# A change to a kernel

A Trainium2 kernel in raw Bass. Each change is traced through the code before it is run; then its result is given, and at the end why.

## The inputs

From the reference program:

~~~python
D_MODEL = 2048
BATCH = 1
SEQ = 256
DEPTH = 1
DEC_BATCH = 8
DEC_SEQ = 4
PAST_LEN = 2048
PAGE_SIZE = 128
MIX_A = D_MODEL // 2
MIX_B = D_MODEL - MIX_A
A_HEAD = 64
A_HEADS = MIX_A // A_HEAD
A_DECAY_RANK = 64
A_ICL_RANK = 64
A_GATE_RANK = 128
A_GN_EPS = A_HEAD * 1e-5
B_HEADS = 4
B_DV = MIX_B // B_HEADS
B_DQK = B_DV // 2
B_CONV = 4
B_CHUNK = 64
PEER_HEADS = 8
PEER_NKEYS = 128
PEER_NEXP = PEER_NKEYS * PEER_NKEYS
PEER_DKEY = 256
PEER_TOPK = 16
PEER_BLOCK = 128
NORM_EPS = 1e-6
A_SHIFT_COLS = 3 * MIX_A + A_DECAY_RANK + A_ICL_RANK + A_GATE_RANK
B_QK_COLS = 2 * B_HEADS * B_DQK
B_REST_COLS = 2 * MIX_B + 2 * B_HEADS
N_IN = A_SHIFT_COLS + B_QK_COLS + B_REST_COLS
A_SPLITS = (MIX_A, 2 * MIX_A, 3 * MIX_A, 3 * MIX_A + A_DECAY_RANK, 3 * MIX_A + A_DECAY_RANK + A_ICL_RANK)
B_SPLITS = (MIX_B, 2 * MIX_B, 2 * MIX_B + B_HEADS)
kernel_name = 'hybrid_rwkv7_mlstm_peer_step'
~~~

The reference program's inputs, by name, type and shape:

~~~text
x_prompt: float32 [1, 256, 2048]
x_sample: float32 [8, 4, 2048]
c_prompt: float32 [1, 2048]
c_sample: float32 [8, 2048]
state_rwkv_shift: float32 [1, 8, 3328]
state_rwkv_wkv: float32 [1, 8, 16, 64, 64]
state_mlstm_conv: float32 [1, 8, 3, 1024]
state_mlstm_C: float32 [1, 8, 4, 128, 256]
state_mlstm_n: float32 [1, 8, 4, 128]
state_mlstm_m: float32 [1, 8, 4]
w_ada: float32 [1, 2048, 12288]
b_ada: float32 [1, 12288]
norm_mix_g: float32 [1, 2048]
w_in: float32 [1, 2048, 6408]
a_mu: float32 [1, 3328]
a_w0: float32 [1, 1024]
a_w2: float32 [1, 64, 1024]
a_a0: float32 [1, 1024]
a_a2: float32 [1, 64, 1024]
a_g2: float32 [1, 128, 1024]
a_kk: float32 [1, 1024]
a_ka: float32 [1, 1024]
a_rk: float32 [1, 16, 64]
a_lnw: float32 [1, 1024]
a_lnb: float32 [1, 1024]
b_conv_w: float32 [1, 4, 1024]
b_conv_b: float32 [1, 1024]
b_ig_bias: float32 [1, 4]
b_fg_bias: float32 [1, 4]
b_norm_g: float32 [1, 1024]
w_out: float32 [1, 2048, 2048]
norm_ffn_g: float32 [1, 2048]
peer_wq: float32 [1, 2048, 2048]
peer_keys: float32 [1, 2, 8, 128, 128]
peer_u: float32 [1, 16384, 2048]
peer_v: float32 [1, 16384, 2048]
w_ada_final: float32 [2048, 4096]
b_ada_final: float32 [4096]
norm_final_g: float32 [2048]
~~~

## The kernel

This version passes the check below. Parts that the changes do not touch are left out, as marked.

~~~python
import math
from contextlib import ExitStack
import numpy as np
import concourse.bass as bass
from concourse import mybir
F32 = mybir.dt.float32
F32R = mybir.dt.float32r
U32 = mybir.dt.uint32
ALU = mybir.AluOpType
ACT = mybir.ActivationFunctionType
AX = mybir.AxisListType
P = 128
D = 2048
KT = D // P
TP, NB, TS = 256, 8, 4
SM = NB * TS
N = TP + SM
NS = NB + 1
MIX = D // 2
MT = MIX // P
AH, AHD = 16, 64
SHIFT = 3 * MIX + 256
AT = SHIFT // P
BH, DQK, DV = 4, 128, 256
CONV = 4
L = 64
# ... lines 27 to 29 left out
PH, NK, TOPK = 8, 128, 16
NEG = -3.0e38
def columns(sizes):
    at, out = 0, {}
# ... lines 34 to 38 left out
LEVELS = 6
# ... lines 40 to 46 left out
ARENA = 53208
RING_SLOTS = 4
M_CST0 = 0
M_MODS = M_CST0 + CST0_N
# ... lines 51 to 54 left out
M_SILC = M_CST1 + (CST1_N + 7) // 8 * 8
AUX, AUX_N = columns([("n0", NB * BH), ("m0", NB), ("conv", MT * NB * 3), ("shift", AT * NB), ("wg", KT * 36),
                      ("w2", MIX), ("a2", MIX), ("g2", MIX)])
M_AUX = M_SILC + KT * 32
M_ADAS = M_AUX + (AUX_N + 7) // 8 * 8
M_YMIX = M_ADAS + D
M_H = M_YMIX + KT * N
M_Q = M_H + KT * N
QUARTER = NK // 4
# ... lines 64 to 66 left out
M_ACTS = M_H2HI + KT * N
M_VACT = M_ACTS + 2 * QUARTER * N
M_PICKT = M_VACT + 8 * N
M_X1 = 45200
M_HOT = M_X1 + KT * N
# ... lines 72 to 75 left out
M_SMALL = M_HOT
# ... lines 77 to 84 left out
        at, n = cols[name]
# ... lines 86 to 115 left out
    at, n = CST1["sel"]
# ... lines 117 to 133 left out
    def link(self, ins):
        self.n = self.n + 1
        ins.then_inc(self.sem, 1)
        self.eng.wait_ge(self.sem, self.n)
def build(nc, T):
    ctx = ExitStack()
    with ctx:
        kept = ctx.enter_context(nc.sbuf_tensor("kept", [P, M_BASE], F32))
        staged = ctx.enter_context(nc.sbuf_tensor("staged", [P, ARENA - M_BASE], F32))
        ps = [ctx.enter_context(nc.psum_tensor(f"bank{i}", [P, 512], F32)) for i in range(8)]
        sems = {}
        def S(name):
            if name not in sems:
                sems[name] = ctx.enter_context(nc.semaphore(name))
            return sems[name]
        def words(at, *dims, rows=P, first=0):
            mem, at = (kept, at) if at < M_BASE else (staged, at - M_BASE)
            v = mem[first:first + rows, at:at + math.prod(dims)]
            if len(dims) > 1:
                names = "abcd"[:len(dims)]
                v = v.rearrange(f"p ({' '.join(names)}) -> p {' '.join(names)}", **dict(zip(names[1:], dims[1:])))
            return v
# ... lines 156 to 164 left out
        def over(v, axis, n):
            v = v.unsqueeze(axis)
            return v.broadcast_to([n if i == axis else d for i, d in enumerate(v.shape)])
        ident, ones, iota = cst0("ident"), cst0("ones"), cst0("iota")
        blk = cst1("blk")
        mods = words(M_MODS, 8, KT, NS)
        SH_A, SC_A, G_A, SH_C, SC_C, G_C, SH_F, SC_F = range(8)
# ... lines 172 to 227 left out
        za = ARENA - (2 * MT + 2) * N
# ... lines 229 to 234 left out
        b0 = M_Q + 2 * MT * N
# ... lines 236 to 246 left out
        HW = AH * AHD
        G = words(m1, AH, 5, L)
        m2 = m1 + 5 * AH * L
# ... lines 250 to 272 left out
        assert s0 + 1024 <= m2
        vm, SAm = words(m2, 4, NB, AHD), words(m2 + 2 * HW, 4, NB, AHD)
        G_s = words(M_AUX + AUX["a2"][0], 2, 2, 2, 2 * SM)
        Ti_s, Tt_s, X_s, mk_s = (words(M_AUX + AUX["a2"][0] + 4 * HS + e * HS, 4, SM) for e in range(4))
        SA_s = words(M_AUX + AUX["w2"][0], 4, AHD)
        Yt = words(M_AUX + AUX["w2"][0] + 256, 2, 2, AHD)
        h2 = words(M_H2, KT, N)
# ... lines 280 to 297 stand in the diff
        sc = words(m4, 3, GR, NK)
        rest = words(m4 + 3 * GR * NK, GR, NK)
        eq = words(m4 + 3 * GR * NK, PH * TOPK, TOPK)
        assert 4 * GR * NK <= QUARTER * N
        top = words(M_SMALL, GR, TOPK)
        topi = words(M_SMALL + 256, GR, TOPK)
        topf = words(M_SMALL + 512, GR, TOPK)
        posi = words(M_SMALL + 768, PH, TOPK)
        part = words(M_SMALL + 256, 2, PH, TOPK)
        partf = words(M_SMALL, 2, PH, TOPK)
        psum8 = words(M_SMALL + 896, 3, 2, PH)
# ... lines 309 to 323 left out
        base = nc.lookup_mloc(kept).addr
        assert nc.lookup_mloc(staged).addr == base + 4 * M_BASE
        def parts(name, at, *dims):
            t = nc.alloc_sbuf_tensor_at(name, [P, math.prod(dims)], F32R, offset=base + 4 * at)[:, :]
            if len(dims) > 1:
                names = "abcd"[:len(dims)]
                t = t.rearrange(f"p ({' '.join(names)}) -> p {' '.join(names)}", **dict(zip(names[1:], dims[1:])))
            return t
        ring_lo = parts("ring_lo", M_RING, RING_SLOTS, D)
        hi_front = [parts("hi_front0", q5, D), parts("hi_front1", M_ADAS, D)]
        hi_peer = parts("hi_peer", M_HI2, 2, D)
        h_hi, h_lo = parts("h_hi", q5 + D, KT, N), parts("h_lo", M_H, KT, N)
        assert q5 + D + KT * N <= za
        early = [words(q5 + D + KT * N + b * D, D) for b in range(2)]
        assert (q5 + D + KT * N) % 8 == 0 and q5 + D + KT * N + 2 * D <= za + MT * N
# ... lines 339 to 346 stand in the diff
            names = " ".join("xyz"[:len(v.shape) - 2])
            return v[..., TP:N].rearrange(f"p {names} (b t) -> p {names} b t", t=TS)
        ADA_TILES, Z_TILES = KT, 2 * AT - 2
        n_ada0 = 0
        n_z = n_ada0 + 2 * ADA_TILES
        n_ada1 = n_z + 50
        n_wo = n_ada1 + 4 * ADA_TILES
        n_q = n_wo + KT
        n_p = n_q + KT
        SEG = QUARTER
        segments = [("u", 0), ("u", 1), ("v", 0), ("u", 2), ("v", 1), ("u", 3), ("v", 2), ("v", 3)]
        n_end = n_p + len(segments) * SEG
        landed = [S(f"slot{i}_landed") for i in range(RING_SLOTS)]
        used = S("weights_used")
        def arrived(eng, n, i=0):
            eng.wait_ge(landed[n % RING_SLOTS], (i + (n // RING_SLOTS + 1)) * 16)
        def dense_index(n):
            return n - n_z if n < n_ada1 else n - n_wo + 50
        def acts_split_n(n):
            s = (n - n_p) // SEG
            return SEG * sum(what == "v" for what, _ in segments[:s]) + (n - n_p) % SEG
        def hi_slot(n):
            return hi_front[n % 2] if n < n_ada1 else hi_out[n % 2] if n < n_q else hi_peer[:, n % 2]
# ... lines 370 to 389 stand in the diff
        SPREAD_BANKS, GATE_BANKS, OUT_BANKS = (2, 3), (0, 1), (2, 3)
        STATE_BANKS = ((0, 1, 4, 5), (4, 5, 6, 7))
        x1_sum = ps[4]
        def y_at(kt):
            return (kt + MT) % KT
        def head_rows(f, n=8):
            return slice(64 + 32 * (f // 4), 64 + 32 * (f // 4) + n)
        PART = [slice(64 * e, 64 * e + 64) for e in range(2)]
        QUAD = [slice(32 * e, 32 * e + 32) for e in range(4)]
# ... lines 399 to 402 left out
        def t_sums(it, level, q, e):
            last = level == LEVELS - 1
# ... lines 405 to 426 left out
        def _(sp):
            def load(n, src, i=0, wait=True):
                if wait:
                    sp.wait_ge(used, i * RING_SLOTS + (n - RING_SLOTS + 1))
                sp.dma_start(ring[n % RING_SLOTS], src).then_inc(landed[n % RING_SLOTS], 16)
            def ada(j):
                part = ada_order[j]
                w, at = (T["w_ada"], part * D) if part < 6 else (T["w_adaf"], (part - 6) * D)
                for b in range(4):
                    for q in range(4):
                        n = ada_tile(j, b) + q
                        src = w[q * 512:(q + 1) * 512, at + b * 512:at + (b + 1) * 512]
                        if n >= RING_SLOTS:
                            sp.wait_ge(used, n - RING_SLOTS + 1)
                        sp.dma_start(ring[n % RING_SLOTS].rearrange("p (k c) -> p k c", k=4),
                                     src.rearrange("(k p) c -> p k c", p=P)).then_inc(landed[n % RING_SLOTS], 16)
            def tiles(n, src, count, at=0):
                with sp.Fori(0, count // RING_SLOTS) as i:
                    for j in range(RING_SLOTS):
                        load(n + j, src[bass.ds(i * RING_SLOTS + (at + j), 1)].rearrange("o p c -> (o p) c"), i)
            def load_gates(q, i, slot):
                sp.wait_ge(S("gates_applied"), i * 2 + (8 * (q - 1) + slot + 1))
                at = bass.ds(i * (2 * CHUNK * QUARTER) + slot * CHUNK * QUARTER, CHUNK * QUARTER)
                sp.dma_start(gates_in[slot], gates_dram[q - 1][:, at]).then_inc(S(f"gates_in{slot}"), 16)
# ... lines 451 to 453 left out
            def load_early(q, body, i=0):
                at = G_A * D + body * 512
                cols = slice(at, at + 512) if isinstance(i, int) else bass.ds(i * 512 + at, 512)
                if q >= 2 or body or not isinstance(i, int):
                    sp.wait_ge(S("early_used"), i * 4 + (4 * body + q - 1))
# ... lines 459 to 487 left out
            def load_out(j, i):
                load(n_wo + j, T["w_out"][bass.ds(i * RING_SLOTS + j, 1)].rearrange("o p c -> (o p) c"), i)
            with sp.Fori(0, 1) as i:
                for j in range(RING_SLOTS):
                    load_out(j, i)
            sp.wait_ge(S("wkv_sum"), 2)
            sp.dma_start(x1[:, 0:X_FRONT], T["x"][:, 0:X_FRONT]).then_inc(S("x_front"), 16)
# ... lines 495 to 505 stand in the diff
                if s == 3:
                    for slot in range(2):
                        sp.wait_ge(S(f"gates_stored{slot}"), 16 * (2 * GATE_BODIES + 1))
                if what == "u" and q < 2:
                    tiles(n0, T["peer_u"], SEG, q * QUARTER)
                elif what == "u":
                    with sp.Fori(0, SEG // 8) as i:
                        for j in range(8):
                            load(n0 + j, T["peer_u"][bass.ds(i * 8 + (q * QUARTER + j), 1)].rearrange("o p c -> (o p) c"),
# ... lines 515 to 517 left out
                else:
                    for half in range(2):
                        with sp.Fori(0, SEG // 16) as i:
                            for j in range(8):
# ... lines 522 to 524 left out
                                sp.wait_ge(used, i * 8 + (n - RING_SLOTS + 1))
                                sp.dma_start(ring[n % RING_SLOTS].rearrange("p (b d) -> p b d", b=2),
                                             src.rearrange("b a d -> a b d")).then_inc(landed[n % RING_SLOTS], 16)
                                if s == 6 and j % 4 == 3:
                                    load_gates(3, half * 2 + i, j // 4)
            sp.wait_ge(S("y_done"), 1)
            for b in range(4):
                sp.wait_ge(S("y_done_act"), sum(kt < 4 * b + 4 for kt in YN_ACT))
                sp.wait_ge(S("y_done_pool"), sum(kt < 4 * b + 4 for kt in YN_POOL))
                sp.dma_start(T["y"][:, 4 * b:4 * b + 4], yn[:, 4 * b:4 * b + 4]).then_inc(S("y_stored"), 16)
            sp.wait_ge(S("y_stored"), 64)
        @block.gpsimd
        def _(pool):
            for name, count in (("z_free", 2), ("zq_free", 2), ("zx_free", 2), ("out_free", 2), ("q_free", 2),
                                ("hot_done", 3), ("gelu_done", 4), ("gates_copied", 3), ("gates_stored0", 16),
                                ("gates_stored1", 16), ("g_mul", 3), ("x1_squared", 1), ("gates_applied", 2)):
                pool.sem_inc(S(name), count)
# ... lines 542 to 545 left out
            def lo(n, i=0):
                for at, c in enumerate(half_order(n)):
                    cols = slice(c * D // 2, (c + 1) * D // 2)
                    pool.wait_ge(S("hi_ready"), i * 8 + (2 * dense_index(n) + at + 1))
                    pool.tensor_tensor(ring_lo[:, n % RING_SLOTS, cols], ring[n % RING_SLOTS][:, cols],
                                       hi_slot(n)[:, cols].bitcast(F32), ALU.subtract).then_inc(S("lo_ready"), 1)
            def lo_tiles(n, count):
                with pool.Fori(0, count // RING_SLOTS) as i:
                    for j in range(RING_SLOTS):
                        lo(n + j, i)
# ... lines 556 to 558 left out
            pool.wait_ge(used, n_z + 50)
# ... lines 560 to 600 left out
            pool.wait_ge(S("masked_ready"), MASKS + 2)
            pool.wait_ge(S("tok_done"), GRAMS + 2)
            pool.tensor_tensor(vm, over(vtok_s2, 2, NB), over(over(cst1("seq"), 1, 4), 3, AHD), ALU.mult).then_inc(S("vm_ready"), 1)
            pool.wait_ge(S("rk_taken"), MT)
            pool.tensor_tensor(kf, kf, vf, ALU.mult).then_inc(S("bonus_ready"), 1)
            pool.wait_ge(S("state_step"), CH)
# ... lines 607 to 633 stand in the diff
            for at, kt in enumerate(LATE_SUMS):
                pool.wait_ge(S("squares"), 1 + KT + kt + 1)
                if at:
                    pool.wait_ge(S("late_sum"), at)
                pool.tensor_tensor(ysq[:, 0], ysq[:, 0], ysq[:, kt], ALU.add).then_inc(S("late_sum"), 1)
            pool.wait_ge(S("final_step"), 4)
            pool.tensor_tensor(yn[:, :, TP:N], yn[:, :, TP:N], over(xs3, 1, KT), ALU.mult).then_inc(S("final_step"), 1)
            pool.wait_ge(S("final_step"), 5)
            pool.tensor_tensor(samp(yn), samp(yn), over(mods[:, SH_F, :, 1:], 3, TS), ALU.add).then_inc(S("y_done"), 1)
            for kt in YN_POOL:
                pool.wait_ge(S("xn_ready"), KT + kt + 1)
# ... lines 645 to 647 left out
        def _(pe):
            def matmul(out, lhsT, rhs, start=True, stop=True):
                return pe.matmul(out, lhsT, rhs, start=start, stop=stop)
            def turn(out, in_):
                return pe.transpose(out, in_, ident[0:in_.shape[0], 0:in_.shape[0]])
            def norm_sum(sq, first, bank, parts, step=0):
                for kt in range(parts):
                    if kt == 0 or step:
                        pe.wait_ge(S("squares"), first + kt * step)
                    mm = matmul(ps[bank][:, 0:N], ones, sq[:, kt, :], kt == 0, kt == parts - 1)
                mm.then_inc(S("square_sum"), 1)
# ... lines 659 to 665 left out
            def ada_step(j, quarter, q):
# ... lines 667 to 679 left out
                mm.then_inc(used, 1)
# ... lines 681 to 695 left out
                mm.then_inc(S("early_used"), 1)
            def early_turn(i):
                pe.wait_ge(S("ada_copied"), i + 9)
                matmul(ps[7][:, bass.ds(i * (4 * NS), 4 * NS)], early_row, cst1("fold")).then_inc(S("ada_turned"), 1)
            def ada_more(count):
# ... lines 701 to 719 stand in the diff
                    elif split and kt % SPLITS[split][0] == 0:
                        pe.wait_ge(S("act_split"), SPLIT_BASE[split] + SPLITS[split][1] * (kt // SPLITS[split][0] + 1))
# ... lines 722 to 728 stand in the diff
                w = P if b < 2 else SM
                for q in range(3):
                    mm = turn(ps[4 + b][:, q * P:q * P + w], pick[0:w, b, q, :])
                mm.then_inc(S("picks_turned"), 1)
            pe.wait_ge(S("inputs_ready"), 1)
# ... lines 734 to 743 left out
            def gate_part(b):
                pe.wait_ge(S("act_split"), SPLIT_BASE["h"] + 5 * (b + 1))
# ... lines 746 to 822 left out
            def update(h, u, bank):
                pe.wait_ge(S("upd_used"), h * NS + (u - 3 if u >= 4 else 0))
                matmul(ps[bank][:, 0:DV], kwm[QUAD[u % 4], u // 4, :], vtok_s[QUAD[u % 4], h, 0:DV]).then_inc(S("upd_ready"), 1)
# ... lines 826 to 1139 left out
            def gate(i):
                f = HEAD_ORDER[i]
                if i >= 2:
                    pe.wait_ge(S("act_split"), SPLIT_BASE["y"] + 1 + i - 1)
                matmul(ps[GATE_BANKS[i % 2]][:, 0:N], aux("g2")[:, f * P:(f + 1) * P], low[:, 1, :]).then_inc(S("gate_sum"), 1)
            def spread(i):
# ... lines 1146 to 1148 left out
                matmul(ps[SPREAD_BANKS[i % 2]][:, 0:N], cst1("sel")[head_rows(f), (f % 4) * P:(f % 4 + 1) * P],
                       words(M_AUX, N, rows=8, first=head_rows(f).start)).then_inc(S("head_spread"), 1)
# ... lines 1151 to 1158 left out
                    gate(i)
                if 1 <= i <= 4:
                    new_states(1, 1, i - 1)
            pe.wait_ge(S("spread_used"), MT - 1)
            with pe.Fori(0, KT // 4) as i:
# ... lines 1164 to 1178 stand in the diff
                w = P if b < 2 else SM
                if b == 2:
                    pe.wait_ge(S("score_copied"), 1)
                for g in range(GR):
                    key = (g % 2) * PH + g // 2
                    mm = matmul(ps[4 * (b % 2) + g // 4][0:w, (g % 4) * NK:(g % 4 + 1) * NK], qT[:, g, b * P:b * P + w],
                                keys[:, key, :])
# ... lines 1186 to 1220 left out
            def v_tile(n, i, first, last, taken, gelus=None):
# ... lines 1222 to 1228 left out
                for dt, e in turns:
# ... lines 1230 to 1235 left out
                    cols = slice((e * 8 + dt) * P, (e * 8 + dt + 1) * P)
# ... lines 1237 to 1241 left out
                mm.then_inc(used, 1)
            def v_segment(s, q):
                n0 = n_p + s * SEG
                for half in range(2):
                    n = n0 + half * SEG // 2
                    before = 16 * q + 8 * half - 8
                    for j in range(4):
                        v_tile(n + j, 0, j == 0, False, before if before >= 0 else None,
                               min(q + 2, 4) * SEG if j == half == 0 and s < 7 else None)
                    with pe.Fori(1, 3) as i:
                        for j in range(4):
# ... lines 1253 to 1258 stand in the diff
                else:
                    pe.wait_ge(S("gates_copied"), 12 * GATE_BODIES + 3)
                    v_segment(s, q)
            pe.wait_ge(S("out_taken"), 57)
            pe.wait_ge(S("squares"), 1 + KT + KT - 1)
            matmul(ps[0][:, 0:N], ones, ysq[:, KT - 2, :], True, False)
            pe.wait_ge(S("late_sum"), len(LATE_SUMS))
            matmul(ps[0][:, 0:N], ones, ysq[:, 0, :], False, False)
            pe.wait_ge(S("squares"), 1 + KT + KT)
            matmul(ps[0][:, 0:N], ones, ysq[:, KT - 1, :], False, True).then_inc(S("square_sum"), 1)
        @block.scalar
        def _(act):
            chain = Chain(act, S("act_step"))
            eps = prm("eps", 0)
            def activate(out, in_, func, **kw):
                return act.activation(out, in_, func, **kw)
            def copy(out, in_):
                return act.activation(out, in_, ACT.Copy)
            def root(out, in_, scale, bias):
                return act.activation(out, in_, ACT.Sqrt, bias=bias, scale=scale)
            def norm_root(roots, c, bank):
                act.wait_ge(S("square_sum"), c)
                root(roots[:, 0, :], ps[bank][:, 0:N], 1.0 / D, eps).then_inc(S("norm_root"), 1)
            def ada_take(j, quarter):
                act.wait_ge(used, ada_tile(j, quarter) + 4)
                copy(adas[:, quarter * P:(quarter + 1) * P], ada_bank(j, quarter)[:, 0:P]).then_inc(S("ada_copied"), 1)
# ... lines 1285 to 1298 left out
            def early_take(i, first):
                act.wait_ge(S("early_used"), i * 4 + 4 * (first + 1))
                act.wait_ge(S("ada_turned"), i + (first + 5))
                copy(early_row, ps[6][:, 0:P]).then_inc(S("ada_copied"), 1)
            def hi(n, i=0):
                act.wait_ge(landed[n % RING_SLOTS], (i + (n // RING_SLOTS + 1)) * 16)
                if n >= n_z + 2:
                    act.wait_ge(used, i * 4 + (n - 1))
                for c in half_order(n):
                    cols = slice(c * D // 2, (c + 1) * D // 2)
                    copy(hi_slot(n)[:, cols], ring[n % RING_SLOTS][:, cols]).then_inc(S("hi_ready"), 1)
# ... lines 1310 to 1321 left out
            activate(csig, craw, ACT.Sigmoid).then_inc(S("cond_sig"), 1)
# ... lines 1323 to 1325 left out
            ins.then_inc(S("squares"), 1)
# ... lines 1327 to 1330 left out
            copy(wg_hi, aux("wg", KT, 36)).then_inc(S("act_hi"), 1)
            for b in range(4):
# ... lines 1333 to 1337 left out
                kts = slice(4 * b, 4 * b + 4)
# ... lines 1339 to 1341 left out
                act.wait_ge(S("inputs_ready"), 1 + 2 * b + 1)
                for kt in range(4 * b, 4 * b + 4):
                    activate(h_hi[:, kt, 0:TP], hT[:, kt, 0:TP], ACT.Identity, bias=mods[:, SH_A, kt, 0:1]
                             ).then_inc(S("act_hi"), 1)
                act.wait_ge(S("inputs_ready"), 1 + 2 * b + 2)
                copy(h_hi[:, kts, TP:N], hT[:, kts, TP:N]).then_inc(S("act_hi"), 1)
# ... lines 1348 to 1350 left out
            act.wait_ge(S("inputs_ready"), 11)
            with act.Fori(0, 2) as i:
                for j in range(4):
                    if j == 3:
                        early_take(i, 0)
                    act.wait_ge(used, i * 4 + (n_z + j + 1))
# ... lines 1357 to 1359 left out
                    copy(zqs[:, j % 2, :, 3:7], ps[j % 2][:, TP:N].rearrange("p (b t) -> p b t", t=TS)).then_inc(S("z_free"), 1)
                    copy(zqs[:, j % 2, :, 0:3],
                         conv0[:, bass.ds(i * 4 + j, 1)].rearrange("p o b t -> p (o b) t")).then_inc(S("zq_full"), 1)
                    act.wait_ge(S("conv_ready"), i * 4 + (j + 1))
                    activate(conv[:, 1, 0:TP + 56], conv[:, 0, 0:TP + 56], ACT.Sigmoid).then_inc(S("sig_ready"), 1)
# ... lines 1365 to 1436 left out
            for f in range(MT):
                for q, dst, bias in ((0, sig, "w0"), (1, B, "a0")):
                    act.wait_ge(S("low_sum"), 2 * f + q + 1)
                    activate(dst[:, f, :], ps[2 * q + f % 2][:, 0:N], ACT.Sigmoid, bias=prm(bias, f)).then_inc(S("low_used"), 1)
            act.wait_ge(S("head_sum"), 1)
            root(headed, ps[4][64:128, 0:N], 1.0, prm("zero", 0, rows=64, first=64)).then_inc(S("head_root"), 1)
# ... lines 1443 to 1450 left out
            activate(ar[:, :, 0, :], sig, ACT.Exp, scale=rate).then_inc(S("decays_ready"), 1)
            activate(ar[:, :, 1, :], lg, ACT.Exp, scale=rate).then_inc(S("decays_ready"), 1)
            act.wait_ge(S("k_new"), 1)
            activate(kd, lg, ACT.Exp, scale=-rate).then_inc(S("decays_ready"), 1)
# ... lines 1455 to 1458 left out
            for p in range(PAIRS):
                for u, dst in enumerate((vtok2, ktok2, G, AV)):
                    for half in range(2):
# ... lines 1462 to 1465 left out
                        copy(out, ps[4 + half][:, :].rearrange("p (h x) -> p h x", h=8)).then_inc(S("tok_done"), 1)
# ... lines 1467 to 1476 left out
                for i in range(1, LEVELS):
                    for q in range(2):
                        act.wait_ge(S("x_sum"), x_sums(p, i, q))
                        copy(X[:, 8 * q:8 * q + 8].rearrange("p h t -> p (h t)"), ps[q][:, :]).then_inc(S("x_copied"), 1)
                    if p == 1 and i >= 2:
                        for e in range(2):
                            f = 2 * (i - 2) + e
                            act.wait_ge(S("rk_sum"), f + 1)
                            copy(k[:, f, :], ps[4 + e][:, 0:N]).then_inc(S("rk_taken"), 1)
                    ada_more(1)
                    ada_more(1)
                for g in range(2):
                    act.wait_ge(S("pu_ready"), 4 * p + g + 1)
                    copy(PU[:, 4 * g:4 * g + 4].rearrange("p h e x -> p (h e x)"), ps[g][:, :]).then_inc(S("pu_act"), 1)
# ... lines 1491 to 1504 left out
            copy(ktok_s2.rearrange("p h x -> p (h x)"), ps[1][:, 0:256]).then_inc(S("tok_done"), 1)
            act.wait_ge(S("x_sum"), X_SUMS + 2)
            copy(X_s.rearrange("p h t -> p (h t)"), ps[0][:, 0:4 * SM]).then_inc(S("x_copied"), 1)
# ... lines 1508 to 1513 left out
            copy(SA_s.rearrange("p h i -> p (h i)"), ps[1][:, 0:256]).then_inc(S("sample_copied"), 1)
# ... lines 1515 to 1522 left out
            copy(y_hi[:, 0:MT], ymix[:, MT:KT]).then_inc(S("act_hi"), 1)
# ... lines 1524 to 1529 left out
            for f in range(MT):
                act.wait_ge(S("centred"), f + 1)
                activate(ysq_mix[:, f, :], ymix[:, f, :], ACT.Square).then_inc(S("ysq_ready"), 1)
            act.wait_ge(S("head_sum"), 2)
            root(headed, ps[2][64:128, 0:N], 1.0 / AHD, prm("gneps", 0, rows=64, first=64)).then_inc(S("head_root"), 1)
            hi(n_wo)
            act.wait_ge(S("wkv_stored"), 16)
            hi(n_wo + 1)
            for i, f in enumerate(HEAD_ORDER):
                act.wait_ge(S("gated"), i + 1)
# ... lines 1540 to 1574 stand in the diff
                for q in range(4):
                    ins = copy(sc[0:w, b, 4 * q:4 * q + 4].rearrange("p g k -> p (g k)"), ps[4 * (b % 2) + q][0:w, :])
                ins.then_inc(S("score_copied"), 1)
            for s, (what, q) in enumerate(segments):
                n0 = n_p + s * SEG
                def tile(i, j, ahead=True):
                    act.wait_ge(used, i * 4 + (n0 + j + 1))
                    if ahead:
                        hi(n0 + j + 2, i)
# ... lines 1584 to 1586 left out
                def y_square(kt):
                    act.wait_ge(S("out_taken"), 48 + kt + 1)
                    activate(ysq[:, kt, :], xo[:, kt, :], ACT.Square).then_inc(S("squares"), 1)
# ... lines 1590 to 1610 left out
                elif s == 0:
# ... lines 1612 to 1615 left out
                    activate(best, best, ACT.Exp).then_inc(S("exp_done"), 1)
# ... lines 1617 to 1639 left out
            for kt in YN_ACT:
                act.wait_ge(S("xn_ready"), KT + kt + 1)
# ... lines 1642 to 1644 left out
        def _(dve):
            chain = Chain(dve, S("dve_step"))
            link = chain.link
            tt = dve.tensor_tensor
            stt = dve.scalar_tensor_tensor
            def ts(out, in_, s1, s2, op0, op1=None):
                if op1 is None:
                    return dve.tensor_scalar(out, in_, s1, None, op0)
                return dve.tensor_scalar(out, in_, s1, s2, op0, op1)
# ... lines 1654 to 1658 left out
            tt(silc[:, :, 0:NS], craw, csig, ALU.mult).then_inc(S("inputs_ready"), 1)
            dve.wait_ge(S("norm_root"), 1)
            link(dve.reciprocal(rms[:, 1, :], rms[:, 0, :]))
            dve.wait_ge(S("act_hi"), 1)
            tt(wg_lo, aux("wg", KT, 36), wg_hi.bitcast(F32), ALU.subtract).then_inc(S("act_split"), 1)
# ... lines 1664 to 1672 left out
            for b in range(4):
                kts = slice(4 * b, 4 * b + 4)
                m = mods[:, SH_A, kts]
                dve.wait_ge(S("mods_raw"), 2 + b)
                tt(m, m, over(prm("bada", SH_A * KT + 4 * b, 4), 2, NS), ALU.add).then_inc(S("inputs_ready"), 1)
                dve.wait_ge(S("inputs_ready"), 1 + 2 * b + 1)
                tt(hs[:, kts], hs[:, kts], over(mods[:, SH_A, kts, 1:], 3, TS), ALU.add).then_inc(S("inputs_ready"), 1)
                for kt in range(4 * b, 4 * b + 4):
                    dve.wait_ge(S("act_hi"), HI_BASE["h"] + 5 * b + kt % 4 + 1)
# ... lines 1682 to 1690 left out
            for is_k in range(2):
                scale = 1.0 if is_k == 0 else DQK ** -0.5
# ... lines 1693 to 1744 left out
            for first, count, dst in ((0, 2, r), (8, 4, words(za, 2 * MT, N))):
                base = chain.n
# ... lines 1747 to 1958 left out
            dve.wait_ge(S("act_hi"), HI_BASE["y"] + 1)
            tt(y_lo[:, MT:KT], ymix[:, MT:KT], y_hi[:, 0:MT].bitcast(F32), ALU.subtract).then_inc(S("act_split"), 1)
# ... lines 1961 to 1978 left out
            def low_part(i):
                f = HEAD_ORDER[i]
                dve.wait_ge(S("act_hi"), HI_BASE["y"] + 1 + i + 1)
                tt(y_lo[:, f], ps[GATE_BANKS[i % 2]][:, 0:N], y_hi[:, y_at(f)].bitcast(F32), ALU.subtract
                   ).then_inc(S("act_split"), 1)
# ... lines 1984 to 2001 left out
            def gated_add(src, dst, gate, gate_s):
                own = src[:, TP:N].rearrange("p (b t) -> p b t", t=TS)
                link(tt(own, own, over(gate_s, 2, TS), ALU.mult))
                stt(out=dst[:, 0:TP], in0=src[:, 0:TP], scalar=gate, in1=dst[:, 0:TP], op0=ALU.mult, op1=ALU.add)
                return tt(dst[:, TP:N], src[:, TP:N], dst[:, TP:N], ALU.add)
            dve.wait_ge(S("mods_raw"), parts_stored(7))
            add_bias(2, 6)
            dve.wait_ge(S("x_front"), 16)
            sums = x1sq[:, 0]
# ... lines 2011 to 2059 stand in the diff
                R = slice(0, w)
                dve.wait_ge(S("score_copied"), b + 1)
                cand = sc[:, b].rearrange("p g k -> p (g k)").rearrange("p (h k) -> p h k", h=PH)
                rest2 = rest.rearrange("p g k -> p (g k)").rearrange("p (h k) -> p h k", h=PH)
                def best16(src, rest, out, index, groups):
# ... lines 2065 to 2067 left out
                    for g in range(groups):
                        dve.max_index(index[R, g, 0:8], out[R, g, 0:8], src[R, g])
# ... lines 2070 to 2112 left out
            def hot_rows(i, j, e):
# ... lines 2114 to 2116 left out
                    def at(row):
                        return pickT[:, row, bass.ds(token + t, 1)]
                    ts(hot1[:, e, t, :], ps[7][:, 0:NK], at(0), at(2), ALU.is_equal, ALU.mult)
                i2 = pickT[:, 1, bass.ds(token, HOT_TOKENS)]
                tt(hot2[:, e], over(ps[7][:, 0:NK], 1, HOT_TOKENS), over(i2, 2, NK), ALU.is_equal).then_inc(S("hot_ready"), 1)
# ... lines 2122 to 2132 left out
            def apply_gates(q, i, slot):
                dve.wait_ge(S(f"gates_in{slot}"), i * 16 + 16 * (4 * (q - 1) + 1))
                a = acts[q % 2][:, :, bass.ds(i * (2 * CHUNK) + slot * CHUNK, CHUNK)]
                tt(a, a, gates_in[slot].rearrange("p (t k) -> p k t", k=QUARTER), ALU.mult).then_inc(S("gates_applied"), 1)
            def split_acts(n, q, at, i=0):
                dve.wait_ge(used, i * 4 + (n - 1))
                a = acts[q % 2][:, bass.ds(i * 8 + at, 2), :]
                dve.tensor_copy(act_hi[:, n % 2], a).then_inc(S("acts_hi"), 1)
                dve.wait_ge(S("acts_hi"), i * 4 + (acts_split_n(n) + 1))
                tt(act_lo[:, n % 2], a, act_hi[:, n % 2].bitcast(F32), ALU.subtract).then_inc(S("acts_split"), 1)
            def v_acts(s, q):
# ... lines 2144 to 2146 left out
                for half in range(2):
# ... lines 2148 to 2155 left out
                    elif s == 7 and half == 1:
                        for j in range(1, 16):
                            split_acts(n1 + j, q, 2 * j)
                            if j == 9:
                                dve.wait_ge(S("squares"), 1 + KT + 8)
# ... lines 2161 to 2164 left out
                        dve.sem_inc(S("final_step"), 1)
# ... lines 2166 to 2230 left out
def kernel(x_prompt, x_sample, c_prompt, c_sample, state_rwkv_shift, state_rwkv_wkv, state_mlstm_conv,
# ... lines 2232 to 2242 left out
        at, n = PRM[name]
# ... lines 2244 to 2249 left out
    at = PRM["gatebias"][0]
# ... lines 2251 to 2259 left out
    w2, a2 = np.zeros((P, MIX), f), np.zeros((P, MIX), f)
# ... lines 2261 to 2280 left out
    arrays, T = {}, {}
    for name, a in ins.items():
        arrays[f"in_{name}"] = np.ascontiguousarray(a)
        T[name] = nc.dram_tensor(f"in_{name}", a.shape, F32, kind="ExternalInput").ap()
    for name, shape in OUTS.items():
        T[name] = nc.dram_tensor(f"out_{name}", shape, F32, kind="ExternalOutput").ap()
# ... lines 2287 to 2300 left out
~~~

## The check

Each version is built for the chip and then run in the instruction-level simulator with its race detector on. The run must end, and the outputs must be finite and agree with the reference within bounds. A version can fail by a data race, a semaphore race, a deadlock, NaN or inf, wrong values, a read of memory that it has not written, or a refusal by the build. The simulator fills memory that was never written with NaN and refuses most reads of bytes that still belong to an earlier tile.

## Change 1, to the kernel above

~~~diff
--- before.py
+++ after.py
@@ -280,18 +280,22 @@
         x1 = words(M_X1, KT, N)
         X_FRONT = 4
         assert M_X1 + X_FRONT * N <= m3
-        keys = words(30520, KT, NK)
+        AW = N + NS + 1
+        A_HI = M_H + 4 * HW
+        keys = words(M_SMALL + 1200, KT, NK)
         qT = words(M_ACTS, KT, N)
-        assert M_ACTS + KT * N <= 30520 and 30520 + KT * NK <= M_ACTS + QUARTER * N
+        assert M_ACTS + KT * N <= A_HI and M_SMALL + 1200 + KT * NK <= ARENA
         m4 = M_ACTS + QUARTER * N
-        x1sq = words(m4, KT, N)
-        rms2 = words(m4 + KT * N, 2, N)
+        x1sq = words(m2, 3, N)
+        rms2 = words(m2 + 3 * N, 2, N)
+        sample_rows = words(m2 + 5 * N, 2, 4, SM)
+        shift_q = words(m2 + 5 * N + 8 * SM, 2, NS)
+        assert m2 + 5 * N + 8 * SM + 2 * NS <= M_X1
         gain2_at = m4 + KT * N + 2 * N
         gain2 = words(m4 + KT * N + 2 * N, KT, NS)
         xt_s = words(m4 + KT * N + 2 * N + KT * NS, SM)
         ysq_mix = words(b0, MT, N)
-        m_hi_out = (b0 + MT * N + 7) // 8 * 8
-        assert m4 + 3 * N <= m_hi_out and m_hi_out + D <= gain2_at
+        assert A_HI + 2 * KT * AW <= gain2_at
         m_yhi = (m4 + KT * N + 2 * N + KT * NS + SM + 7) // 8 * 8
         assert m_yhi + KT * N <= m2
         GR = 2 * PH
@@ -339,8 +343,9 @@
         wg_at = za + MT * N
         wg_hi, wg_lo = parts("wg_hi", wg_at, KT, 36), parts("wg_lo", wg_at + KT * 36, KT, 36)
         y_hi, y_lo = parts("y_hi", m_yhi, KT, N), parts("y_lo", M_YMIX, KT, N)
-        hi_out = [parts("hi_out0", m_hi_out, D), parts("hi_out1", 30520 - D, D)]
-        assert m_yhi + KT * N <= m2 and M_ACTS + KT * N <= 30520 - D
+        hi_out = [parts("hi_out0", za + MT * N, D), parts("hi_out1", M_AUX + AUX["w2"][0], D)]
+        assert m_yhi + KT * N <= m2 and za + MT * N + D <= ARENA and D <= 2 * MIX
+        a_hi, a_lo = parts("a_hi", A_HI, KT, AW), parts("a_lo", A_HI + KT * AW, KT, AW)
         h2_hi, h2_lo = parts("h2_hi", M_H2HI, KT, N), parts("h2_lo", M_H2, KT, N)
         act_hi, act_lo = parts("act_hi", M_VACT, 2, 2, N), parts("act_lo", M_VACT + 4 * N, 2, 2, N)
         def samp(v):
@@ -370,20 +375,18 @@
         def half_order(n):
             return (1, 0) if n_wo <= n < n_q else (0, 1)
         SPLITS = {"h": (4, 5), "y": (8, 1)}
-        HI_BASE = {"h": 1, "y": 21, "h2": 30}
-        SPLIT_BASE = {"h": 1, "y": 21, "h2": 30}
+        HI_BASE = {"h": 1, "y": 21, "a": 30, "h2": 51}
+        SPLIT_BASE = {"h": 1, "y": 21, "a": 30, "h2": 51}
         YN_POOL = [3, 6, 9, 12, 14]
         YN_ACT = [kt for kt in range(KT) if kt not in YN_POOL]
         LATE_SUMS = range(8, KT - 2)
-        H2_POOL = list(range(3, KT, 2))
-        H2_DVE = [kt for kt in range(KT) if kt not in H2_POOL]
-        XN_ORDER = [0, 1, 3, 2] + [kt for b in range(5, KT, 2) for kt in (b, b - 1)]
-        HI_ORDER = [0, 1, 2, 4] + [kt for b in range(3, KT - 3, 2) for kt in (b, b + 3)] + [13, 15]
-        def xn_made(kt):
-            return XN_ORDER.index(kt) + 1
-        def h2_high(kt):
-            at = HI_ORDER.index(kt)
-            return HI_BASE["h2"] + at + 1 + (at >= 2)
+        def a_count(kt):
+            return 1 + 5 * (kt // 4) + kt % 4 + 1
+        def a_sample_count(b):
+            return 1 + 5 * (b + 1)
+        H2_SAMPLES_AT = 4
+        def h2_count(kt):
+            return kt + 1 + (kt >= H2_SAMPLES_AT)
         HEAD_ORDER = (0, 4, 1, 5, 2, 6, 3, 7)
         def head_bank(f):
             return 2 * (f // 4) + f % 2
@@ -495,11 +498,13 @@
             sp.wait_ge(S("gated"), MT)
             sp.wait_ge(S("wkv_new"), MT)
             sp.dma_start(x1[:, X_FRONT:KT], T["x"][:, X_FRONT:KT]).then_inc(S("x_back"), 16)
-            sp.dma_start(keys, T["keys"]).then_inc(S("keys_in"), 16)
             with sp.Fori(1, KT // RING_SLOTS) as i:
                 for j in range(RING_SLOTS):
                     load_out(j, i)
-            tiles(n_q, T["w_q"], KT)
+            tiles(n_q, T["w_q"], RING_SLOTS)
+            sp.wait_ge(used, n_q)
+            sp.dma_start(keys, T["keys"]).then_inc(S("keys_in"), 16)
+            tiles(n_q + RING_SLOTS, T["w_q"], KT - RING_SLOTS, RING_SLOTS)
             v_dram = T["peer_v"].rearrange("(a b) d -> b a d", b=NK)
             for s, (what, q) in enumerate(segments):
                 n0 = n_p + s * SEG
@@ -607,27 +612,13 @@
             pool.dma_start(T["wkv_p"], state).then_inc(S("wkv_stored"), 16)
             for j in range(2):
                 lo(n_wo + j)
-            def pool_low(kt):
-                pool.wait_ge(S("act_hi"), h2_high(kt))
-                pool.tensor_tensor(h2_lo[:, kt, 0:TP], h2[:, kt, 0:TP], h2_hi[:, kt, 0:TP].bitcast(F32),
-                                   ALU.subtract).then_inc(S("pool_split"), 1)
             for j in range(2, RING_SLOTS):
                 lo(n_wo + j)
             pool.wait_ge(S("wkv_new"), MT)
             pool.dma_start(T["wkv_s"], wkv_s).then_inc(S("wkv_stored"), 16)
             lo_tiles(n_wo + RING_SLOTS, KT - RING_SLOTS)
             pool.wait_ge(S("wkv_stored"), 32)
-            lo(n_q)
-            for kt in H2_POOL:
-                h2_kt = h2[:, kt, 0:TP]
-                pool.wait_ge(S("xn_ready"), xn_made(kt))
-                pool.tensor_scalar(h2_kt, h2_kt, mods[:, SH_C, kt, 0:1], None, ALU.add).then_inc(S("pool_shift"), 1)
-                if kt > H2_POOL[0]:
-                    pool_low(kt - 2)
-            pool_low(H2_POOL[-1])
-            for j in range(1, RING_SLOTS):
-                lo(n_q + j)
-            lo_tiles(n_q + RING_SLOTS, n_end - n_q - RING_SLOTS)
+            lo_tiles(n_q, n_end - n_q)
             for slot in range(2):
                 pool.wait_ge(S(f"c_stored{slot}"), 32)
             pool.wait_ge(S("final_step"), 1)
@@ -701,19 +692,25 @@
                 ada_places.append(count)
                 for _ in range(min(count, len(pending))):
                     ada_step(*pending.pop(0))
+            def x1_norm_sum():
+                pe.wait_ge(S("squares"), 1 + KT)
+                matmul(x1_sum[:, 0:N], ones, x1sq[:, 0, :], True, False)
+                pe.wait_ge(S("x1_squared"), KT + 1)
+                matmul(x1_sum[:, 0:N], ones, x1sq[:, 1 + (KT - 1) % 2, :], False, True).then_inc(S("square_sum"), 1)
             def dense(n, hi, lo, i, bank, split=None, middle=None):
                 w_hi, w_lo = hi_slot(n), ring_lo[:, n % RING_SLOTS]
                 rows = [*range(MT, KT), *range(MT)] if split == "y" else [*range(KT)]
                 for kt in range(KT):
                     ka = rows[kt]
-                    if kt == 8 and middle is not None:
+                    if kt == 8 and middle == "norm":
+                        x1_norm_sum()
+                    elif kt == 8 and middle is not None:
                         early_step(i, middle)
                     if kt % 8 == 0:
                         pe.wait_ge(S("lo_ready"), i * 8 + (2 * dense_index(n) + kt // 8 + 1))
-                    if split == "h2":
+                    if split == "a":
                         if kt % 4 == 0:
-                            pe.wait_ge(S("act_split"), SPLIT_BASE["h2"] + 1 + sum(t < kt + 4 for t in H2_DVE))
-                            pe.wait_ge(S("pool_split"), sum(t < kt + 4 for t in H2_POOL))
+                            pe.wait_ge(S("act_split"), SPLIT_BASE["a"] + a_sample_count(kt // 4))
                     elif split == "y":
                         if kt % 8 == 0:
                             pe.wait_ge(S("act_split"), SPLIT_BASE["y"] + (1 if kt == 0 else 1 + MT))
@@ -722,7 +719,7 @@
                     cols = slice(ka * P, (ka + 1) * P)
                     kh = y_at(ka) if split == "y" else ka
                     for e, (w, a, at) in enumerate(((w_hi, hi, kh), (w_hi, lo, ka), (w_lo, hi, kh))):
-                        mm = matmul(ps[bank][:, 0:N], w[:, cols], a[:, at, :], kt == 0 and e == 0,
+                        mm = matmul(ps[bank][:, 0:a.shape[2]], w[:, cols], a[:, at, :], kt == 0 and e == 0,
                                     kt == KT - 1 and e == 2)
                 mm.then_inc(used, 1)
             def turn_picks(b):
@@ -1164,15 +1161,13 @@
                 for j in range(4):
                     pe.wait_ge(S("out_free"), i * 4 + (j + 1))
                     dense(n_wo + j, y_hi, y_lo, i, OUT_BANKS[j % 2], "y")
-            pe.wait_ge(S("squares"), 1 + KT)
-            matmul(x1_sum[:, 0:N], ones, x1sq[:, 0, :], True, False)
-            pe.wait_ge(S("x1_squared"), KT + 1)
-            matmul(x1_sum[:, 0:N], ones, x1sq[:, 1 + (KT - 1) % 2, :], False, True).then_inc(S("square_sum"), 1)
-            pe.wait_ge(S("out_free"), KT + 2)
-            with pe.Fori(0, KT // 4) as i:
+            for j in range(4):
+                pe.wait_ge(S("q_free"), j + 1)
+                dense(n_q + j, a_hi, a_lo, 0, j % 2, "a", "norm" if j == 0 else None)
+            with pe.Fori(1, KT // 4) as i:
                 for j in range(4):
                     pe.wait_ge(S("q_free"), i * 4 + (j + 1))
-                    dense(n_q + j, h2_hi, h2_lo, i, j % 2, "h2")
+                    dense(n_q + j, a_hi, a_lo, i, j % 2, "a")
             pe.wait_ge(S("q_free"), KT + 2)
             pe.wait_ge(S("keys_in"), 16)
             for b in range(3):
@@ -1253,6 +1248,7 @@
                             v_tile(n + j, i, False, False, None)
                     for j in range(4):
                         v_tile(n + j, 3, False, j == 3, None)
+            pe.wait_ge(S("act_split"), SPLIT_BASE["h2"] + KT + 1)
             for s, (what, q) in enumerate(segments):
                 if what == "u":
                     u_segment(s, q)
@@ -1540,35 +1536,30 @@
                 if i == 5:
                     act.wait_ge(S("wkv_sum"), 2)
                 copy(y_hi[:, y_at(f)], ps[GATE_BANKS[i % 2]][:, 0:N]).then_inc(S("act_hi"), 1)
-            def square_out(i, j, m):
-                act.wait_ge(used, i * 4 + (n_wo + m + 1))
-                hi(n_wo + m + 2, i)
-                act.wait_ge(S("out_free"), i * 4 + (m + 3))
-                activate(x1sq[:, 1 + j % 2, :], x1[:, bass.ds(i * 4 + m, 1)].rearrange("p o n -> p (o n)"), ACT.Square
-                         ).then_inc(S("x1_squared"), 1)
-            with act.Fori(0, KT // 4 - 1) as i:
-                for j in range(4):
-                    square_out(i, j, j)
-            with act.Fori(0, 1) as i:
-                for j in range(4):
-                    square_out(i, j, KT - 4 + j)
+            for m in range(KT):
+                act.wait_ge(used, n_wo + m + 1)
+                hi(n_wo + m + 2)
+                act.wait_ge(S("out_free"), m + 3)
+                activate(x1sq[:, 1 + m % 2, :], x1[:, m, :], ACT.Square).then_inc(S("x1_squared"), 1)
+                if m == 0:
+                    act.wait_ge(S("inputs_ready"), 12)
+                    copy(a_hi[:, :, N:N + NS], mods[:, SH_C])
+                    copy(a_hi[:, :, N + NS], mods[:, SH_C, :, 0]).then_inc(S("act_hi"), 1)
+                activate(a_hi[:, m, 0:TP], x1[:, m, 0:TP], ACT.Identity, scale=gain2[:, m, 0:1]).then_inc(S("act_hi"), 1)
+                if m % 4 == 3:
+                    b = m // 4
+                    act.wait_ge(S("inputs_ready"), 13 + b)
+                    copy(a_hi[:, 4 * b:4 * b + 4, TP:N], sample_rows[:, b % 2]).then_inc(S("act_hi"), 1)
             norm_root(rms2, 2, 4)
-            for at, kt in enumerate(HI_ORDER):
-                if at == 2:
-                    act.wait_ge(S("inputs_ready"), 12)
+            for m in range(KT):
+                act.wait_ge(used, n_q + m + 1)
+                hi(n_q + m + 2)
+                if m == H2_SAMPLES_AT:
+                    act.wait_ge(S("inputs_ready"), 17)
                     copy(h2_hi[:, :, TP:N], h2[:, :, TP:N]).then_inc(S("act_hi"), 1)
-                if kt in H2_POOL:
-                    act.wait_ge(S("pool_shift"), H2_POOL.index(kt) + 1)
-                    copy(h2_hi[:, kt, 0:TP], h2[:, kt, 0:TP]).then_inc(S("act_hi"), 1)
-                else:
-                    act.wait_ge(S("xn_ready"), xn_made(kt))
-                    activate(h2_hi[:, kt, 0:TP], h2[:, kt, 0:TP], ACT.Identity, bias=mods[:, SH_C, kt, 0:1]
-                             ).then_inc(S("act_hi"), 1)
-            with act.Fori(0, KT // 4) as i:
-                for j in range(4):
-                    act.wait_ge(used, i * 4 + (n_q + j + 1))
-                    hi(n_q + j + 2, i)
-                    copy(qT[:, bass.ds(i * 4 + j, 1)].rearrange("p o n -> p (o n)"), ps[j % 2][:, 0:N]).then_inc(S("q_free"), 1)
+                act.wait_ge(S("xn_ready"), m + 1)
+                activate(h2_hi[:, m, 0:TP], h2[:, m, 0:TP], ACT.Identity, bias=mods[:, SH_C, m, 0:1]
+                         ).then_inc(S("act_hi"), 1)
             for b in range(3):
                 w = P if b < 2 else SM
                 act.wait_ge(S("scores"), b + 1)
@@ -2011,49 +2002,73 @@
             dve.memset(x1sq[:, 2], 0.0)
             link(dve.memset(sums, 0.0))
             link(stt(out=gain2, in0=mods[:, SC_C], scalar=1.0, in1=over(prm("gffn"), 2, NS), op0=ALU.add, op1=ALU.mult))
-            base = chain.n
-            for first, last in ((0, X_FRONT // 4), (X_FRONT // 4, KT // 4)):
-                if first:
+            dve.sem_inc(S("inputs_ready"), 1)
+            def a_low(kt):
+                dve.wait_ge(S("act_hi"), HI_BASE["a"] + a_count(kt))
+                stt(out=a_lo[:, kt, 0:TP], in0=x1[:, kt, 0:TP], scalar=gain2[:, kt, 0:1],
+                    in1=a_hi[:, kt, 0:TP].bitcast(F32), op0=ALU.mult, op1=ALU.subtract).then_inc(S("act_split"), 1)
+            def a_low_samples(b):
+                kts = slice(4 * b, 4 * b + 4)
+                dve.wait_ge(S("act_hi"), HI_BASE["a"] + a_sample_count(b))
+                tt(a_lo[:, kts, TP:N], sample_rows[:, b % 2], a_hi[:, kts, TP:N].bitcast(F32), ALU.subtract
+                   ).then_inc(S("act_split"), 1)
+            for m in range(KT):
+                if m == X_FRONT:
                     dve.wait_ge(S("x_back"), 16)
-                with dve.Fori(first, last) as i:
-                    chain.n = i * 4 + base
-                    for j in range(4):
-                        dve.wait_ge(S("x1_squared"), i * 4 + (j + 1))
-                        dve.wait_ge(S("squares"), i * 4 + (j + 1))
-                        tt(sums, sums, x1sq[:, 1 + (j + 1) % 2], ALU.add).then_inc(S("squares"), 1)
-                        dve.wait_ge(used, i * 4 + (n_wo + j + 1))
-                        dve.wait_ge(S("out_free"), i * 4 + (j + 2))
-                        def at(a):
-                            return a[:, bass.ds(i * 4 + j, 1)].rearrange("p o n -> p (o n)")
-                        ga = at(mods[:, G_A])
-                        gated_add(ps[OUT_BANKS[j % 2]], at(x1), ga[:, 0:1], ga[:, 1:NS]).then_inc(S("out_free"), 1)
-            chain.n = base + KT
-            dve.wait_ge(S("out_free"), KT + 2)
+                dve.wait_ge(S("x1_squared"), m + 1)
+                dve.wait_ge(S("squares"), m + 1)
+                tt(sums, sums, x1sq[:, 1 + (m + 1) % 2], ALU.add).then_inc(S("squares"), 1)
+                dve.wait_ge(used, n_wo + m + 1)
+                dve.wait_ge(S("out_free"), m + 2)
+                gated_add(ps[OUT_BANKS[m % 2]], x1[:, m, :], mods[:, G_A, m, 0:1], mods[:, G_A, m, 1:NS]
+                          ).then_inc(S("out_free"), 1)
+                if m == 1:
+                    dve.wait_ge(S("act_hi"), HI_BASE["a"] + 1)
+                    tt(a_lo[:, :, N:N + NS], mods[:, SH_C], a_hi[:, :, N:N + NS].bitcast(F32), ALU.subtract)
+                    tt(a_lo[:, :, N + NS], mods[:, SH_C, :, 0], a_hi[:, :, N + NS].bitcast(F32), ALU.subtract
+                       ).then_inc(S("act_split"), 1)
+                if m % 4 == 3:
+                    b = m // 4
+                    dve.wait_ge(S("out_free"), m + 3)
+                    tt(sample_rows[:, b % 2].rearrange("p k (b t) -> p k b t", t=TS), samp(x1[:, 4 * b:4 * b + 4]),
+                       over(gain2[:, 4 * b:4 * b + 4, 1:], 3, TS), ALU.mult).then_inc(S("inputs_ready"), 1)
+                if m:
+                    a_low(m - 1)
+                    if m % 4 == 0:
+                        a_low_samples(m // 4 - 1)
+            a_low(KT - 1)
+            a_low_samples(KT // 4 - 1)
             h2s = samp(h2)
-            link(tt(h2s, samp(x1), over(gain2[:, :, 1:], 3, TS), ALU.mult))
             dve.wait_ge(S("norm_root"), 2)
             link(dve.reciprocal(ps[3][:, 0:N], rms2[:, 0, :]))
+            link(dve.tensor_copy(rms2[:, 1, :], ps[3][:, 0:N]))
+            def q_out(m):
+                q, sh = ps[m % 2], shift_q[:, m % 2]
+                dve.wait_ge(used, n_q + m + 1)
+                dve.tensor_copy(sh, q[:, N:N + NS])
+                link(tt(q[:, 0:N], q[:, 0:N], rms2[:, 1, :], ALU.mult))
+                ts(qT[:, m, 0:TP], q[:, 0:TP], sh[:, 0:1], None, ALU.add)
+                tt(qT[:, m, TP:N].rearrange("p (b t) -> p b t", t=TS), q[:, TP:N].rearrange("p (b t) -> p b t", t=TS),
+                   over(sh[:, 1:], 2, TS), ALU.add).then_inc(S("q_free"), 1)
             def h2_low(kt):
-                dve.wait_ge(S("act_hi"), h2_high(kt))
+                dve.wait_ge(S("act_hi"), HI_BASE["h2"] + h2_count(kt))
                 stt(out=h2_lo[:, kt, 0:TP], in0=h2[:, kt, 0:TP], scalar=mods[:, SH_C, kt, 0:1],
                     in1=h2_hi[:, kt, 0:TP].bitcast(F32), op0=ALU.add, op1=ALU.subtract).then_inc(S("act_split"), 1)
-            def h2_row(kt):
-                stt(out=h2[:, kt, 0:TP], in0=x1[:, kt, 0:TP], scalar=gain2[:, kt, 0:1], in1=ps[3][:, 0:TP],
+            for m in range(KT):
+                stt(out=h2[:, m, 0:TP], in0=x1[:, m, 0:TP], scalar=gain2[:, m, 0:1], in1=ps[3][:, 0:TP],
                     op0=ALU.mult, op1=ALU.mult).then_inc(S("xn_ready"), 1)
-            lows = list(H2_DVE)
-            for at, kt in enumerate(XN_ORDER):
-                h2_row(kt)
-                if at == 1:
+                if m == 2:
+                    link(tt(h2s, samp(x1), over(gain2[:, :, 1:], 3, TS), ALU.mult))
                     link(tt(h2[:, :, TP:N], h2[:, :, TP:N], over(ps[3][:, TP:N], 1, KT), ALU.mult))
                     tt(h2s, h2s, over(mods[:, SH_C, :, 1:], 3, TS), ALU.add).then_inc(S("inputs_ready"), 1)
-                if at % 2 and at > 1:
-                    h2_low(lows.pop(0))
-                if at == 5:
-                    dve.wait_ge(S("act_hi"), HI_BASE["h2"] + 3)
+                if m:
+                    h2_low(m - 1)
+                if m == H2_SAMPLES_AT + 1:
+                    dve.wait_ge(S("act_hi"), HI_BASE["h2"] + H2_SAMPLES_AT + 1)
                     tt(h2_lo[:, :, TP:N], h2[:, :, TP:N], h2_hi[:, :, TP:N].bitcast(F32), ALU.subtract
                        ).then_inc(S("act_split"), 1)
-            for kt in lows:
-                h2_low(kt)
+                q_out(m)
+            h2_low(KT - 1)
             iota16 = iota[:, 0:TOPK]
             for b in range(3):
                 w = P if b < 2 else SM
~~~

### Trace

1. Hunks in order.
 - Layout: `AW` = 298, `A_HI`, `keys` to M_SMALL+1200, `x1sq` (3 rows) and `rms2` to m2, new `sample_rows` and `shift_q`.
 - `hi_out` moves to za+MT*N and the w2/a2 columns; new `a_hi`/`a_lo`.
 - Bases: "a" 30, "h2" 51; new count functions.
 - SP: keys load moved behind `used` n_q; w_q tiles split 4+12.
 - Pool: shift and low-split work removed.
 - PE: `x1_norm_sum` inside tile n_q; q projection reads `a_hi`/`a_lo` in banks 0 and 1; new wait before the u segments.
 - ScalarE: unrolled w_out loop, `a_hi` writes, then h2 highs.
 - VectorE: unrolled adds, `a_low`, `q_out`, h2 rows and lows.

2. Space. N=288, so M_SMALL = 45200+4608 = 49808. Keys occupy 51008..53056, below 53208. `psum8` ends at M_SMALL+944, below 1200. za = 53208-5184 = 48024, so `hi_out0` is 50328..52376 and overlaps keys. The keys DMA waits `used` n_q, when all w_out tiles have been read. That closes the overlap.

3. What held 50328..52376 before `hi(n_wo)`? za rows 8 to 15 are part of `words(za, 2*MT, N)`. x_back waits for `gated` although x1 reaches only rows 0 to 6, which fits the live bonus product being in the first eight rows and a dead v in the last. The naming lines are left out, so this is not proved.

4. `hi_out1` covers w2 and a2 exactly (2048 words). `SA_s`, `Yt` and `G_s` lie there. `hi(n_wo+1)` follows `head_sum` 2, so the sample outputs are made. AUX widths give w2 at M_AUX+1016. Does `hi_peer` touch it? `hi(n_q)` is issued at m=14 after only `used` n_q-1, while tile n_q-1 still reads `hi_out1`. The asserts put M_H2HI between M_AUX+5368 and M_AUX+5624. Were `hi_peer` directly below it, they would overlap; were h2 between them, `hi_peer` would end at or before M_AUX+1016. The M_HI2 line is left out, so this stays a real risk.

5. `a_hi` runs from M_H+4096 for 9536 words. It follows the sample state, covers the old `ysq_mix`, and ends by gain2_at. ScalarE writes it after `used` n_wo+1 and `out_free` 3, past head and gate work. The wkv_p store is held by `wkv_stored` 16. qT overlaps the sample state, but q needs `lo_ready` for n_q, behind Pool's `wkv_stored` 32. The score copy overlaps `a_lo` and gain2 only after `q_free` 18, which follows the last h2 row.

6. x1sq at m2 replaces vm and SAm. Do the late `new_states` matmuls still read them at VectorE's memset? The state additions precede it as far as printed order shows; their lines are left out.

7. Counts for "a". ScalarE: constants 31, rows 0 to 3 32..35, samples 36, row 4 37. `a_count(4)` = 7, giving 37. Last: samples 51. VectorE's splits: constants at m=1, row 0, then at m=4 row 3 and samples, 36. PE waits 36, 41, 46, 51. Base h2 = 51 agrees.

8. `inputs_ready`: the old next value was 12. `dve.sem_inc` makes 12 only after the linked gain2 write, which also follows `add_bias(2, 6)`. Samples give 13..16 and h2 gives 17, matching the waits.

9. First trips. VectorE m=0 adds the zero buffer, then row 0, `out_free` 3. ScalarE squares row 0, emits constants and row 0. VectorE m=1 needs `x1_squared` 2 and `act_hi` 31, both available. At m=3 VectorE waits `out_free` 6 from its own add and writes `sample_rows[0]`; ScalarE m=3 copies it. Reuse at m=11 follows the wait in `a_low_samples(0)` at m=4. The x1sq pair alternates and row 15 reaches PE separately. No cycle forms.

10. Norm: tile n_q at kt=8 waits `squares` 17 and `x1_squared` 17. VectorE makes 17 at m=15 without needing norm; ScalarE makes its own after `out_free` 18. Bank 4 holds the sum while banks 0 and 1 hold q: separate zero regions. `norm_root` follows and VectorE proceeds. `hi(n_q+1)` is already issued, so PE can fill both q banks.

11. `q_out(m)` waits `used` n_q+m+1; PE needs `q_free` m+1 with two initial credits, so tile m waits for q_out(m-2). Right. The width is 298 fp32, within one 512-value bank, which the Trainium skill's PSUM page requires. Each VectorE instruction has at most one PSUM tensor: rms was copied to SBUF `rms2[:,1]` for this. `shift_q` is covered by the linked multiply behind it. Column 0 is the prompt shift and 1..8 the samples; column 297 is padding, written in both halves.

12. h2: ScalarE rows 0..3 give 52..55, samples 56, row 4 57; `h2_count(4)` = 6 agrees. At m=5 VectorE waits 56. `h2_low` replaces h2 only after ScalarE read the row. The total is 17 increments, 68, as PE waits. Bank 3 holds the reciprocal until row 15; scores use bank 3 only after `q_free` 18. `h2_hi` overlaps `y_lo`, but all w_out reads are finished.

13. SP: tiles n_q..n_q+3, keys, then i*4+4+j up to row 15. ScalarE runs two ahead to n_p+1, which SP loads after used n_p-2. It closes. Arithmetic: W(gain·x)·rms + W·shift equals the former q.

14. Weighing: counts, banks and formula agree. The riskiest access is `hi_out1`, live while `hi(n_q)` writes `hi_peer`; only the left-out M_HI2 line settles it. A data race would be the failure there or at `hi_out0`. The forecast is a pass with that doubt.

Verdict before the run: it passes the check (chance of passing: 67 in 100).

### Result

The version passed the check. It also gave the right result on a Trainium2 chip.

## Why change 1 passed

A near version failed with a data race:

~~~text
PsumBankConflict: PSUM bank conflict (core 0): PE WRITE(bank3) and the earlier DVE READ(bank3) both use PSUM bank 3, partitions 0-31, and nothing orders them: the earlier instruction is DVE instruction #754 and engine PE is only synchronized with DVE instructions through #753.
[cut]
~~~

From that version to this one:

~~~diff
--- before.py
+++ after.py
@@ -2056,5 +2056,4 @@
                     in1=h2_hi[:, kt, 0:TP].bitcast(F32), op0=ALU.add, op1=ALU.subtract).then_inc(S("act_split"), 1)
             for m in range(KT):
-                q_out(m)
                 stt(out=h2[:, m, 0:TP], in0=x1[:, m, 0:TP], scalar=gain2[:, m, 0:1], in1=ps[3][:, 0:TP],
                     op0=ALU.mult, op1=ALU.mult).then_inc(S("xn_ready"), 1)
@@ -2069,4 +2068,5 @@
                     tt(h2_lo[:, :, TP:N], h2[:, :, TP:N], h2_hi[:, :, TP:N].bitcast(F32), ALU.subtract
                        ).then_inc(S("act_split"), 1)
+                q_out(m)
             h2_low(KT - 1)
             iota16 = iota[:, 0:TOPK]
~~~

The weak place is PSUM bank 3. It holds the reciprocal, and every `h2` row reads it through `in1=ps[3][:, 0:TP]`, row 15 last. For b = 0 the score matmuls write `ps[4 * (b % 2) + g // 4]`, which is banks 0 to 3, with bank 3 for g = 12 to 15. Their guard against VectorE is `pe.wait_ge(S("q_free"), KT + 2)`, that is 18: two initial credits and sixteen `q_out` increments.

`q_out(m)` ends the loop body, so increment 18 comes from an instruction behind the row-15 read on the same strict-FIFO engine.

The near version called `q_out(m)` first. There the eighteenth increment preceded the row-15 `stt`, so PE could start while that read was open. The message fits: PE WRITE of bank 3 against DVE #754, PE synchronized through #753. Likely #753 is the last add of `q_out(15)` and #754 the row-15 `stt`; the message gives only numbers.

The deciding rule, from the PSUM skill page and the message, is that two engines must be ordered on a bank × quadrant. That a wait covers only what precedes the increment follows from the code order. The near version on a chip: not run.

The trace in hindsight. The deciding step is 12: "scores use bank 3 only after `q_free` 18", together with step 5's "which follows the last h2 row". Neither quotes the position of `q_out(m)`, on which both depend.

Step 5 is false in "`a_hi` runs from M_H+4096 for 9536 words": `a_hi` is 16 × 298 = 4768 words, and 9536 is `a_hi` plus `a_lo`. By the same count it is `a_lo`, not `a_hi`, that covers `ysq_mix`.

Step 6 is false in "x1sq at m2 replaces vm and SAm": `x1sq`, `rms2`, `sample_rows` and `shift_q` together end at m2 + 1714, while `SAm` begins at m2 + 2048, so only `vm` is covered.

Steps 3, 4 and 6 rested on left-out lines. The pass shows that the simulator met no fault in the `hi_out0`, `hi_out1` and `x1sq` placements. Step 14 ranked `hi_out1` as riskiest, while the near version broke at bank 3.

To carry over. When VectorE work is interleaved and a later PE phase reuses its PSUM banks, check that the last increment PE waits for stands behind the last read of each of those banks, not only of the bank the semaphore was made for.
